# A change to a kernel

A Trainium2 kernel in raw Bass. Each change is traced through the code before it is run; then its result is given, and at the end why.

## The inputs

From the reference program:

~~~python
D_MODEL = 1024
BATCH = 1
SEQ = 1024
DEPTH = 1
DEC_BATCH = 8
DEC_SEQ = 1
PAST_LEN = 4096
PAGE_SIZE = 128
MLA_HEADS = 8
MLA_NOPE = 64
MLA_ROPE = 32
MLA_VDIM = 64
MLA_Q_RANK = 256
MLA_KV_RANK = 128
MLA_SCALE = (MLA_NOPE + MLA_ROPE) ** -0.5
ROPE_THETA = 10000.0
Q_BLOCK = 128
GLA_HEADS = 4
GLA_DK = 64
GLA_DV = 128
GLA_GATE_RANK = 16
GLA_TAU = 16.0
GLA_CHUNK = 64
MLA_WIDTH = MLA_HEADS * MLA_VDIM
GLA_WIDTH = GLA_HEADS * GLA_DV
MIX_WIDTH = MLA_WIDTH + GLA_WIDTH
IN_SPLITS = (MLA_Q_RANK, MLA_KV_RANK, MLA_ROPE, MLA_WIDTH, GLA_HEADS * GLA_DK, GLA_HEADS * GLA_DK, GLA_WIDTH, GLA_GATE_RANK, GLA_WIDTH)
IN_WIDTH = MLA_Q_RANK + MLA_KV_RANK + MLA_ROPE + MLA_WIDTH + 2 * GLA_HEADS * GLA_DK + GLA_WIDTH + GLA_GATE_RANK + GLA_WIDTH
DEEPNORM_ALPHA = (2 * DEPTH) ** 0.25
DEEPNORM_BETA = (8 * DEPTH) ** -0.25
NORM_EPS = 1e-6
kernel_name = "hybrid_mla_gla_deepnorm_adaln_step"
F32 = jnp.float32
~~~

The reference program's inputs, by name, type and shape:

~~~text
x_prompt: float32 [1, 1024, 1024]
x_sample: float32 [8, 1, 1024]
cache_kv_latent: float32 [1, 320, 128, 128]
cache_k_rope: float32 [1, 320, 128, 32]
state_gla: float32 [1, 8, 4, 64, 128]
page_table: int32 [8, 32]
c_prompt: float32 [1, 1024]
c_sample: float32 [8, 1024]
w_ada: float32 [1, 1024, 3072]
b_ada: float32 [1, 3072]
w_in: float32 [1, 1024, 2480]
q_norm_g: float32 [1, 256]
w_uq: float32 [1, 256, 768]
kv_norm_g: float32 [1, 128]
w_uk: float32 [1, 128, 8, 64]
w_uv: float32 [1, 128, 8, 64]
w_gate_up: float32 [1, 16, 256]
b_gate: float32 [1, 256]
gla_norm_g: float32 [1, 4, 128]
w_out: float32 [1, 1024, 1024]
ln_g: float32 [1, 1024]
ln_b: float32 [1, 1024]
~~~

## The kernel

This version passes the check below. Parts that the changes do not touch are left out, as marked.

~~~python
from contextlib import ExitStack
import numpy as np
import concourse.bass as bass
from concourse import mybir
F32 = mybir.dt.float32
F32R = mybir.dt.float32r
I32 = mybir.dt.int32
U8 = mybir.dt.uint8
# ... lines 9 to 14 stand in the diff
NB = 8
PAST, PAGE = 4096, 128
H, NOPE, ROPE, VD = 8, 64, 32, 64
QK = NOPE + ROPE
QR, KVR = 256, 128
GH, DK, DV, GR = 4, 64, 128, 16
W_CQ, W_CKV, W_KR, W_GM, W_GQ, W_GK, W_GV, W_GL, W_GG, W_END = (
# ... lines 22 to 27 left out
T = SEQ // P
# ... lines 29 to 35 left out
ROWS = 16
SUBS = PAGE // ROWS
PAGES = P // SUBS
HALVES = PAST // (P * ROWS)
NSTEPS = NB * HALVES
UNITS = 5
SPLITS = HALVES + 1
CN = 8448
NEG = -1.0e30
LN_EXP_SET = 6
def shape_constants():
# ... lines 47 to 69 left out
    t = np.stack([np.concatenate([cos, cos], 1), np.concatenate([-sin, sin], 1)], 1)
    c["rope"] = np.ascontiguousarray(
        t.reshape(T + 1, P, 2, ROPE).transpose(1, 0, 2, 3)).astype(np.float32)
    fold = np.zeros((P, 32), np.float32)
    for g in range(4):
# ... lines 75 to 81 stand in the diff
            g1[part + 32 * ch + NB, ch, :P] = 1
            for b in range(NB):
                g1[part + 32 * ch + b, ch, P + b] = 1
    c["pick"] = g1
    own = np.zeros((P, NB, NB), np.float32)
# ... lines 87 to 93 left out
def hybrid_step(nc, a, o):
    with ExitStack() as ctx:
        def sb(name, shape, dt=F32):
            return ctx.enter_context(nc.sbuf_tensor("s_" + name, shape, dt))
# ... lines 98 to 118 left out
        ident = sb("ident", [P, P])
        after = sb("after", [P, P])
# ... lines 121 to 126 left out
        near = sb("near", [P, 32])
        rope = sb("rope", [P, T + 1, 2, ROPE])
        fold = sb("fold", [P, 32])
# ... lines 130 to 136 stand in the diff
        w_gu = sb("w_gu", [GR + 1, GH * DK])
        g_q = sb("g_q", [P, QR])
        g_kv = sb("g_kv", [P, KVR])
        b_gt = sb("b_gt", [P, GH * DK])
        g_gla = sb("g_gla", [P, GH * DV])
        gain = sb("gain", [P, GH])
        modB = sb("modB", [P, 512])
# ... lines 144 to 146 left out
        banks = ctx.enter_context(nc.psum_tensor("banks", [P, 8, 512], F32))
        taken = [0]
        def carve(n, *dims, rows=P, at=None, region=None):
            region = C if region is None else region
            start = taken[0] if at is None else at
            taken[0] = start + n
            v = region[0:rows, start:start + n]
            if len(dims) > 1:
                names = "abcd"[:len(dims)]
                v = v.rearrange(f"p ({' '.join(names)}) -> p {' '.join(names)}",
                                **{k: d for k, d in zip(names, dims)})
            return v
# ... lines 159 to 167 left out
        taken[0] = 0
        carve(512, region=F)
# ... lines 170 to 202 left out
        taken[0] = 0
# ... lines 204 to 222 left out
        S = carve(2 * DV, 2, DV)
        assert taken[0] <= CN, taken[0]
        taken[0] = 0
# ... lines 226 to 231 left out
        LAT, RO = ROWS * KVR, ROWS * ROPE
        def slab(t):
            return z[:, t, W_GV:W_GV + SEQ]
# ... lines 235 to 237 left out
        PTb = [slab(t).rearrange("p (j s) -> p j s", j=T) for t in (5, 6, 7)]
        MLA_AT = 2 * LAT + 2 * RO
        taken[0] = MLA_AT
        QTb = [z[0:QK, 2, W_GV:W_GV + H * P].rearrange("p (h s) -> p h s", h=H), sb("qt1", [QK, H, P]),
               carve(H * P, H, P, rows=QK), sb("qt3", [QK, H, P])]
# ... lines 243 to 250 stand in the diff
        knT = carve(NB)
        s_cqn, s_ckvn, s_kr = zs[:, W_CQ:W_CKV], zs[:, W_CKV:W_KR], zs[:, W_KR:W_GM]
        s_cqT = carve(2 * 32, 2, 32)
# ... lines 254 to 256 left out
        krnT = carve(NB)
# ... lines 258 to 263 left out
        taken[0] = 0
# ... lines 265 to 269 left out
        taken[0] = LAT
# ... lines 271 to 282 left out
        zr = z_flat
        taken[0] = 3 * W_END
        lat = [carve(LAT, at=LAT * i) for i in range(2)]
        kro = [carve(RO, at=2 * LAT + RO * i) for i in range(2)]
        EARLY_SLABS = (1, 2)
        lat.append(None)
# ... lines 289 to 316 stand in the diff
        assert taken[0] <= W_END + W_GV
        taken[0] = W_END + W_GV + SEQ
        wt = carve(NB * SPLITS, NB, SPLITS, region=zr)
        nmin = carve(NB, region=zr)
        nm_all = carve(NB, region=zr)
# ... lines 322 to 341 left out
        gateP = carve(D, at=2 * LAT + D)
# ... lines 343 to 348 left out
        gateS = zs[:, 0:D]
# ... lines 350 to 361 left out
        chain_d = sem("chain_d")
# ... lines 363 to 428 left out
        qt_done = sem("qt_done")
# ... lines 430 to 432 left out
        p_ready = sem("p_ready")
        pn_ready = sem("pn_ready")
        pt_done = sem("pt_done")
        pt_copied = sem("pt_copied")
        pv_done = sem("pv_done")
        mixed = sem("mixed")
        def samp(name):
            return sem("samp_" + name)
        p_padded = samp("padded")
        p_pe = samp("pe_steps")
        PREP = {n: i + 1 for i, n in enumerate((
# ... lines 444 to 446 left out
        p_free = samp("bank_free")
        f_dm = samp("merge_steps")
# ... lines 449 to 452 left out
        p_tabs = samp("tabs")
# ... lines 454 to 460 left out
        p_dec = samp("dec")
        p_q4 = samp("q4")
        p_kz = samp("kz")
        p_qz = samp("qz")
        p_r4 = samp("r4")
# ... lines 466 to 472 stand in the diff
        f_pT = samp("f_pT")
        f_pTc = samp("f_pTc")
        f_o = samp("f_o")
        f_oc = samp("f_oc")
        f_w = samp("f_w")
# ... lines 478 to 480 left out
        gate_b = sem("gate_b")
        gate_bc = sem("gate_bc")
# ... lines 483 to 495 left out
        LAG = 2
# ... lines 497 to 500 left out
        STEPS = [(large, (turns[:v].count("L"),)) if turns[v] == "L" else
# ... lines 502 to 504 left out
        PAIRS = [(i, heads[-1] // 2, s) for s, (i, heads) in enumerate(STEPS) if heads[-1] % 2 == 1]
        N_PAIRS_OF_HEADS = len(PAIRS)
# ... lines 507 to 525 left out
        def groups(s):
            return sum((blocks_of(r) + 3) // 4 for r in range(s))
        HEAD, TAIL = 0, 1
# ... lines 529 to 543 left out
        def projected_before(at):
# ... lines 545 to 550 stand in the diff
            return banks[:, 4 + h % 2, P * (h // 2):P * (h // 2) + P]
# ... lines 552 to 577 left out
        lat_half_rows = a["cache_kv_latent"].rearrange("n (s r) d -> (n s) (r d)", r=ROWS // 2)
        kro_rows = a["cache_k_rope"].rearrange("n (s r) d -> (n s) (r d)", r=ROWS)
        block = ctx.enter_context(nc.Block())
        CONSTS = [
            (ident[:], a["c_ident"]), (after[:], a["c_after"]),
# ... lines 583 to 589 stand in the diff
            (gain[:], a["gla_norm_g"].rearrange("h v -> v h")),
            (g_q[:], a["q_norm_g"].to_broadcast([P, QR])),
            (g_kv[:], a["kv_norm_g"].to_broadcast([P, KVR])),
            (b_gt[:], a["b_gate"].to_broadcast([P, GH * DK])),
            (g_gla[:], a["gla_norm_g"].rearrange("h v -> (h v)").unsqueeze(0).to_broadcast([P, GH * DV])),
# ... lines 595 to 597 left out
        for half in range(2):
# ... lines 599 to 611 left out
        def _(sp):
# ... lines 613 to 669 left out
            with nc.allow_non_contiguous_dma(reason="page numbers"):
                tab = a["page_table"].rearrange("b (c g) -> g (b c)", g=PAGES)
                for g in range(PAGES):
                    sp.dma_start(pt_i[SUBS * g:SUBS * g + SUBS, :], tab[g:g + 1, :].to_broadcast([SUBS, NSTEPS])).then_inc(p_pt, 16)
            sp.wait_ge(p_out, 32)
            sp.wait_ge(S_out, 32)
            sp.dma_start(o_new[:, :, 0:KVR], o["kv_sample"][:, :, 0, :].to_broadcast([H, NB, KVR])).then_inc(p_rows, 16)
# ... lines 677 to 680 left out
            sp.wait_ge(p_free, PREP["kv3"])
# ... lines 682 to 687 left out
                sp.dma_start(w_out[:, k, :], w_out_rows[:, k, :]).then_inc(w_out_in, 16)
# ... lines 689 to 695 stand in the diff
            sp.dma_start(x_t[0:NB, :], a["x_sample"]).then_inc(xt_in, 16)
# ... lines 697 to 713 left out
        def _(pool):
# ... lines 715 to 751 left out
            def keys_of(pair):
                if pair < 2:
                    pool.wait_ge(p_pe, PREP["qlat"])
                else:
                    pool.wait_ge(p_pe, PREP["kv0"] + pair - 2)
                nc.gpsimd.tensor_tensor(s_kz[pair % 2], zs[:, W_GK:W_GV].unsqueeze(1).to_broadcast([NB, 2, 256]),
                                        own8[:, 2 * pair:2 * pair + 2].unsqueeze(2).to_broadcast([NB, 2, 256]), ALU.mult).then_inc(p_kz, 1)
            for n, i in enumerate(BLOCKS):
# ... lines 760 to 769 left out
                nc.gpsimd.tensor_tensor(q3, q3, r3, ALU.add).then_inc(q_roped, 1)
# ... lines 771 to 777 stand in the diff
                    nc.gpsimd.memset(s_qz, 0.0).then_inc(p_padded, 1)
                    pool.wait_ge(p_pt, 16 * PAGES)
                    pool.wait_ge(const_in, N_CONST)
                    nc.gpsimd.tensor_scalar(idx[:], pt_i[:], float(SUBS), sub[:, 0:1], ALU.mult, ALU.add).then_inc(p_idx, 1)
                    pool.wait_ge(p_idx, 1)
                    for half in range(2):
                        nc.gpsimd.tensor_scalar(idx_half[:, half, :], idx[:], 2.0, float(half), ALU.mult, ALU.add).then_inc(p_idx, 1)
# ... lines 785 to 790 stand in the diff
            pool.wait_ge(p_idx, 3)
            pool.wait_ge(qt_done, 2 * T)
# ... lines 793 to 799 left out
            pool.wait_ge(mixed, N_PAIRS_OF_HEADS - 3 * H // 2)
            for v in pTx:
                nc.gpsimd.memset(v, 0.0).then_inc(p_padded, 1)
            pool.wait_ge(pv_done, N_PAIRS_OF_HEADS)
            for n in range(3, UNITS):
                gather(n)
            for n in range(UNITS, NSTEPS):
                pool.wait_ge(f_o, n - UNITS + 1)
# ... lines 808 to 815 left out
        def _(act):
# ... lines 817 to 1039 left out
            def samples_piece(n):
# ... lines 1041 to 1065 left out
                if n == PREP["o"]:
                    act.wait_ge(p_free, n)
                    for h in range(GH):
                        nc.scalar.activation(s_junk[:, P * h:P * h + P], s_o[:, h % 2, P * (h // 2):P * (h // 2) + P], ACT.Square,
                                             accum_out=s_ss[:, h:h + 1]).then_inc(chain_a, 1)
# ... lines 1071 to 1076 left out
            def probabilities(s):
                act.wait_ge(mx_ready, s + 1)
                if s >= 3:
                    act.wait_ge(pt_done, groups(s - 2))
# ... lines 1081 to 1083 left out
                last.then_inc(p_ready, 1)
            def transposed_out(r):
                if r >= 3:
                    act.wait_ge(pv_done, pair_of(r - 3) + 1)
                for g in range((blocks_of(r) + 3) // 4):
                    n = min(4, blocks_of(r) - 4 * g)
                    act.wait_ge(pt_done, groups(r) + g + 1)
# ... lines 1091 to 1113 stand in the diff
                nc.scalar.activation(m_hi[t % 3], mixT[:, :, P * t:P * t + P], ACT.Copy).then_inc(m_hi_ready, 1)
            for s in range(len(STEPS) + LAG):
                if s == 2:
                    act.wait_ge(gated_T, T)
# ... lines 1118 to 1128 stand in the diff
                            probabilities(s)
                        if s == 0:
                            n_a = o_stats(T - 1)
                    if (s, place) in PROJECTED_AT:
                        q_half(*PROJECTED_AT[s, place])
                    if (s, place) in TURNED_AT:
# ... lines 1135 to 1172 stand in the diff
            act.wait_ge(sproj_done, NCH + 1)
            nc.scalar.activation(y_samples, banks[0:NB, 6:8, :].rearrange("p b n -> p (b n)"), ACT.Copy).then_inc(gate_bc, 1)
            def deviation(n, rows):
                act.wait_ge(y_var, n + 1)
                nc.scalar.activation(lr[0:rows, 0:1], bag[0:rows, 1:2], ACT.Ln, bias=eps_t[0:rows], scale=1.0).then_inc(chain_a, 1)
                act.wait_ge(chain_a, n_a + n + 1)
                nc.scalar.activation(lr[0:rows, 1:2], lr[0:rows, 0:1], ACT.Exp, scale=-0.5).then_inc(y_rstd, 1)
# ... lines 1180 to 1186 left out
        def _(dve):
# ... lines 1188 to 1302 left out
            n_d = 9
# ... lines 1304 to 1382 left out
            for t in range(2):
                gate_input(t)
                n_d = gate_parts(t)
                log_decay(t)
            n_d = scaled(0)
            gate_input(2)
            for k in range(T):
                if 1 <= k:
                    gate_out(k - 1)
                if k + 2 < T:
                    n_d = gate_parts(k + 2)
# ... lines 1394 to 1397 left out
                if 0 <= k + 1 < T:
                    n_d = scaled(k + 1)
# ... lines 1400 to 1421 left out
            def samples_piece(n):
# ... lines 1423 to 1433 left out
                if n == PREP["gate"]:
                    dve.wait_ge(p_pe, n)
                    nc.vector.tensor_tensor(s_zg, banks[0:NB, 7, 0:256], b_gt[r8], ALU.add).then_inc(p_free, 1)
                    dve.wait_ge(p_free, n)
# ... lines 1438 to 1440 left out
                if n == PREP["wT0"]:
                    dve.wait_ge(p_free, PREP["q1"])
                    sq3 = sq.rearrange("p (h e) -> p h e", h=H)[:, :, NOPE:QK]
                    rotate(sq3, sq_r.rearrange("p (h e) -> p h e", h=H), cs_s, sn_s, NB, n_d).then_inc(chain_d, 1)
                    dve.wait_ge(chain_d, n_d + 4)
# ... lines 1446 to 1450 left out
                    nc.vector.scalar_tensor_tensor(out=s_la, in0=s_zn, scalar=-1.0 / TAU, in1=s_zm, op0=ALU.mult, op1=ALU.add).then_inc(p_la, 1)
                if n == PREP["qT"]:
# ... lines 1453 to 1465 stand in the diff
                    nc.vector.tensor_scalar(nm[0:H, :, HALVES], banks[0:H, 7, 0:NB], -1.0, None, ALU.mult).then_inc(p_free, 1)
                if n == PREP["T2"]:
                    dve.wait_ge(p_pe, n)
                    nc.vector.tensor_copy(s_decT, banks[:, 7, 0:16].rearrange("p (k b) -> p k b", k=2)).then_inc(p_free, 1)
                    dve.wait_ge(p_padded, 5)
# ... lines 1471 to 1473 left out
                if PREP["kv0"] <= n <= PREP["kv3"]:
                    dve.wait_ge(p_pe, n)
                    dve.wait_ge(p_state_in, 32)
                    dve.wait_ge(p_free, PREP["T2"])
                    for b in range(2 * (n - PREP["kv0"]), 2 * (n - PREP["kv0"]) + 2):
                        for hp in range(2):
                            c0 = 256 * (b % 2) + P * hp
                            last = nc.vector.scalar_tensor_tensor(out=state[:, b, hp, :], in0=state[:, b, hp, :], scalar=s_decT[:, hp, b:b + 1],
                                                                  in1=banks[:, 7, c0:c0 + P], op0=ALU.mult, op1=ALU.add)
                    last.then_inc(p_free, 1)
                if n == PREP["o0"]:
                    nc.vector.tensor_tensor(s_gg, zs[:, W_GG:W_END], g_gla[r8], ALU.mult).then_inc(chain_d, 1)
                    used = 1
                if n == PREP["T3"]:
                    dve.wait_ge(p_pe, n)
                    nc.vector.tensor_copy(mixTs[:, 4:8, 0:NB], banks[:, 7, 0:32].rearrange("p (k b) -> p k b", k=4)).then_inc(p_free, 1)
                return n_d + used
            def samples_gated():
                dve.wait_ge(p_r4, 1)
                dve.wait_ge(chain_d, n_d)
# ... lines 1494 to 1497 left out
            def largest_scores(s):
# ... lines 1499 to 1501 left out
                if i >= PAIRED:
                    diag = score_of(s, 0)[:, P * i:P * i + P]
                    nc.vector.tensor_tensor(diag, diag, future[:], ALU.add).then_inc(chain_d, 1)
                    dve.wait_ge(chain_d, n_d + 1)
                    nc.vector.tensor_reduce(nmx[:, c:c + 1], score_of(s, 0), AX_X, ALU.max, negate=True).then_inc(mx_ready, 1)
                else:
                    diag = banks[:, 2 * (s % 2):2 * (s % 2) + 2, P * i:P * i + P]
                    nc.vector.tensor_tensor(diag, diag, future[:].unsqueeze(1).to_broadcast([P, 2, P]), ALU.add).then_inc(chain_d, 1)
                    dve.wait_ge(chain_d, n_d + 1)
                    nc.vector.tensor_reduce(nmx[:, c:c + 2], banks[:, 2 * (s % 2):2 * (s % 2) + 2, 0:P * (i + 1)], AX_X, ALU.max,
                                            negate=True).then_inc(mx_ready, 1)
                return n_d + 1
            def normalised(s):
                c, nh = 2 * (s % 4), len(STEPS[s][1])
                dve.wait_ge(p_ready, s + 1)
                nc.vector.reciprocal(rinv[:, c:c + nh], rsum[:, c:c + nh]).then_inc(chain_d, 1)
                dve.wait_ge(chain_d, n_d + 1)
                for u in range(nh):
# ... lines 1520 to 1525 stand in the diff
            for s in range(len(STEPS) + 5):
                for p in range(N_PAIRS_OF_HEADS):
                    if s == mixed_at(p):
                        mix(p)
                if piece_at(s, HEAD):
                    n_d = samples_piece(piece_at(s, HEAD))
                if 0 < s < len(STEPS):
                    n_d = largest_scores(s)
                if 1 <= s <= len(STEPS):
                    n_d = normalised(s - 1)
# ... lines 1536 to 1539 left out
                if piece_at(s, TAIL):
# ... lines 1541 to 1571 stand in the diff
            dve.wait_ge(chain_d, n_d)
            nc.vector.tensor_copy(gbc.rearrange("x (j q) -> x j q", q=H), gmin.unsqueeze(1).to_broadcast([NB, P // H, H])).then_inc(f_dm, 1)
            dve.wait_ge(p_pe, PREP["gT"])
# ... lines 1575 to 1584 stand in the diff
            n_d += 2
            dve.wait_ge(chain_d, n_d)
            for f in range(2):
                nc.vector.tensor_scalar(o_q[:, f, :], banks[:, 6 + f, 0:KVR], rden[:, f:f + 1], None, ALU.mult).then_inc(f_dm, 1)
            dve.wait_ge(p_pe, PREP["oT"])
            nc.vector.tensor_copy(oT_lat, banks[:, 6, 256:512].rearrange("p (f x) -> p f x", f=2)).then_inc(f_dm, 1)
            dve.wait_ge(p_pe, PREP["v"])
            nc.vector.tensor_tensor(mixTs[:, 0:4, 0:NB], banks[:, 7, 256:288].rearrange("p (k b) -> p k b", k=4), s_gmT, ALU.mult).then_inc(f_mix, 1)
            def low_mixed(t):
                dve.wait_ge(m_hi_ready, t + 1)
                for half in range(2):
                    part = slice(4 * half, 4 * half + 4)
                    nc.vector.tensor_tensor(m_lo[t % 3][half], mixT[:, part, P * t:P * t + P], m_hi[t % 3][:, part, :], ALU.subtract).then_inc(m_lo_ready, 1)
# ... lines 1598 to 1660 left out
        def _(pe):
# ... lines 1662 to 1828 left out
            def near_products(t, levels):
# ... lines 1830 to 1835 left out
                for n in levels:
                    for hp in range(2):
                        for g in range(4):
                            for par in range(2):
                                rows, c0 = slice(64 * par, 64 * par + 64), P * hp + 32 * g
# ... lines 1841 to 1846 left out
            def far_products(t):
                if t > 0:
                    pe.wait_ge(gated_ready, t)
                for hp in range(2):
                    for par in range(2):
                        rows, c0 = slice(64 * par, 64 * par + 64), P * hp
                        nc.tensor.matmul(banks[0:64, 4 + par, 256 + 64 * hp:320 + 64 * hp], xs[rows, 0, c0:c0 + 64], xs[rows, 0, c0 + 64:c0 + 128],
                                         start=True, stop=True)
                for hp in range(2):
                    for blk in range(2):
                        for par in range(2):
                            rows, c0, at = slice(64 * par, 64 * par + 64), P * hp + 64 * blk, 96 - 32 * blk
# ... lines 1859 to 2047 left out
            def samples_piece(n):
# ... lines 2049 to 2067 left out
                if n in (PREP["wT0"], PREP["wT1"]):
                    for h in range(4):
                        c0 = NOPE * (4 * (n - PREP["wT0"]) + h)
# ... lines 2071 to 2077 left out
                if n == PREP["qlat"]:
                    for h in range(H):
# ... lines 2080 to 2087 stand in the diff
                        last = nc.tensor.transpose(banks[:, 7, NB * q:NB * q + NB], s_la[:, P * q:P * q + P], i8)
                if PREP["kv0"] <= n <= PREP["kv3"]:
                    pair = n - PREP["kv0"]
                    pe.wait_ge(p_kz, pair + 1)
                    for b in range(2):
                        for h in range(GH):
                            rows = slice(64 * (h % 2), 64 * (h % 2) + 64)
                            c0 = 256 * b + P * (h // 2)
# ... lines 2096 to 2112 left out
            def weights_turned(r):
                pe.wait_ge(pn_ready, r + 1)
                for g in range((blocks_of(r) + 3) // 4):
                    k0 = groups(r) + g
                    if k0 >= 2:
                        pe.wait_ge(pt_copied, k0 - 1)
                    for b in range(4 * g, min(4 * g + 4, blocks_of(r))):
                        last = nc.tensor.transpose(banks[:, 4 + k0 % 2, P * (b % 4):P * (b % 4) + P], Pm[r % 3][:, P * b:P * b + P], ident[:])
                    last.then_inc(pt_done, 1)
            def bank_of_queries(at):
                if pieces_before(at):
                    pe.wait_ge(p_free, pieces_before(at))
            def piece(at):
# ... lines 2126 to 2144 stand in the diff
                if 0 < s < len(STEPS):
                    head_scores(s)
                if s == 2:
# ... lines 2148 to 2157 stand in the diff
                            r = s - LAG
                            if s == len(STEPS):
                                products(N_PAIRS_OF_HEADS - 2)
# ... lines 2161 to 2169 left out
                        q_transpose(*TURNED_AT[s, place])
# ... lines 2171 to 2205 stand in the diff
                pe.wait_ge(wo_hi, k + 1)
                if k == 0:
# ... lines 2208 to 2223 left out
            def all_rows(t):
# ... lines 2225 to 2227 left out
                for k, q in turns:
                    out, cols = banks[:, out_bank(t) + q, :], slice(512 * q, 512 * q + 512)
                    nc.tensor.matmul(out, m_hi[t % 3][:, k, :], w_out_hi[k][:, cols], start=(k == 0), stop=False)
                    nc.tensor.matmul(out, m_hi[t % 3][:, k, :], w_out_lo[:, k, cols], start=False, stop=False)
                    last = nc.tensor.matmul(out, low_part(t, k), w_out_hi[k][:, cols], start=False, stop=(k == KT - 1))
# ... lines 2233 to 2272 stand in the diff
            high_rows(0, 1)
            high_rows(0, 2)
            pe.wait_ge(f_dm, MERGE["selw"])
            pe.wait_ge(f_oc, NSTEPS)
# ... lines 2277 to 2286 left out
            pe.wait_ge(f_dm, MERGE["oq"])
# ... lines 2288 to 2347 left out
~~~

## The check

Each version is built for the chip and then run in the instruction-level simulator with its race detector on. The run must end, and the outputs must be finite and agree with the reference within bounds. A version can fail by a data race, a semaphore race, a deadlock, NaN or inf, wrong values, a read of memory that it has not written, or a refusal by the build. The simulator fills memory that was never written with NaN and refuses most reads of bytes that still belong to an earlier tile. The race detector takes semaphore waits and drains, with what follows from them, as order. Queue order serves between TensorE's matmuls and transposes, except in the row-tile case below; on another engine it does not order a compute instruction's write after an earlier compute instruction's read, whatever the distance. It also counts as data races, when nothing orders them, two engines on one PSUM bank and 32-partition quadrant, reads included; two matmuls from different row tiles of one tiling mode into one bank and quadrant; and two Pool instructions in which different Q7 cores both read or both write the same 16 partitions, the cores being counted from each operand's start partition. A wait on an engine's compute instruction covers its earlier compute instructions. Most reads of SBUF or PSUM bytes last written under another tensor's name are refused, padding included.

## Change 1, to the kernel above

~~~diff
--- before.py
+++ after.py
@@ -9,6 +9,7 @@
 ALU = mybir.AluOpType
 ACT = mybir.ActivationFunctionType
 AX_X = mybir.AxisListType.X
+AX_XY = mybir.AxisListType.XY
 P = 128
 D = 1024
 SEQ = 1024
@@ -75,7 +76,9 @@
         for b in range(NB):
             fold[32 * g + b, b] = 1
     c["fold"] = fold
-    c["sel"] = (r[:, None] % H == np.arange(32)[None, :] % H).astype(np.float32)
+    own_head = (r[:, None] % 32 < H) & (r[:, None] % H == np.arange(32)[None, :] % H)
+    floor = np.where(r[:, None] % 32 < H, 3 * NEG, -NEG)
+    c["sel"] = np.concatenate([own_head, floor], 1).astype(np.float32)
     g1 = np.zeros((P, 2, P + 32), np.float32)
     for ch in range(2):
         for part in (0, 64):
@@ -130,7 +133,8 @@
         own = sb("own", [P, NB, NB])
         own8 = sb("own8", [NB, NB])
         sub = sb("sub", [P, 1])
-        sel = sb("sel", [P, 32])
+        sel_floor = sb("sel", [P, 33])
+        sel, floor = sel_floor[:, 0:32], sel_floor[:, 32:33]
         F, F_parts, w_uq = in_turn(("front", [P, 2 * H * QK], F32), ("front_parts", [P, 2 * H * QK], F32R), ("w_uq", [P, 2, H * QK], F32))
         w_uk = sb("w_uk", [P, H * NOPE])
         w_uv = sb("w_uv", [P, H * VD])
@@ -243,8 +247,9 @@
         nmx = carve(8)
         rsum = carve(8)
         rinv = carve(8)
-        qlw = carve(NB * 56, NB, 56)
-        qrw = carve(NB * 32, NB, 32)
+        q_lat = carve(NB * H + 24)
+        q_tiles = carve(NB * 5 * H + 24)
+        nm_own = carve(NB * SPLITS, NB, SPLITS)
         o_new = carve(NB * (KVR + 1), NB, KVR + 1, rows=H)
         s_gmT = carve(4 * NB, 4, NB)
         nm = carve(NB * SPLITS, NB, SPLITS)
@@ -289,28 +294,33 @@
         kro.append(w_uq[:].rearrange("p k n -> p (k n)")[:, 0:RO])
         FIRST_KEYS = (3, 5)
         taken[0] = 3 * W_END
-        pTx = [carve(4 * 4 * 40, 4, 4, 40, region=zr)]
-        p_s = [carve(P, region=zr) for _ in range(2)]
+        pTx = [carve(ROWS * 32, ROWS, 32, region=zr)]
+        p_s = carve(4 * P, region=zr)
         pick = carve(2 * (P + 32), 2, P + 32, region=zr)
         assert taken[0] <= FIRST_KEYS[0] * W_END + W_GV
         taken[0] = 4 * W_END
-        pTx.append(carve(4 * 4 * 40, 4, 4, 40, region=zr))
+        pTx.append(carve(ROWS * 32, ROWS, 32, region=zr))
+        taken[0] = 4 * W_END + 640
         lat.append(carve(LAT, region=zr))
         kro.append(carve(RO, region=zr))
-        kroT1 = carve(4 * P, 4, P, region=zr)
+        kroT1 = carve(RO, region=zr)
         assert taken[0] <= FIRST_KEYS[1] * W_END + W_GV
         taken[0] = FIRST_KEYS[1] * W_END + W_GV + SEQ
         lat.append(carve(LAT, region=zr))
         kro.append(carve(RO, region=zr))
-        latT1 = carve(4 * 512, 4, 512, region=zr)
+        latT1 = carve(LAT, region=zr)
         assert taken[0] <= T * W_END, taken[0]
-        kroT0 = z[:, 0, W_GM:W_GQ].rearrange("p (g s) -> p g s", g=4)
-        def latT(n, j):
-            return slab(FIRST_KEYS[j // 2])[:, 512 * (j % 2):512 * (j % 2) + 512] if n % 2 == 0 else latT1[:, j, :]
+        kroT = [z[:, 0, W_GM:W_GQ], kroT1]
+        def latT(n, half):
+            return slab(FIRST_KEYS[half]) if n % 2 == 0 else latT1[:, SEQ * half:SEQ * half + SEQ]
+        def rows_of(n, half):
+            return slab(EARLY_SLABS[half]) if n % UNITS == 2 else lat[n % UNITS][:, SEQ * half:SEQ * half + SEQ]
+        def tile_queries(b, k):
+            c0 = H * (5 * b + k)
+            return q_tiles[:, c0:c0 + 32]
         def cached(n, r):
             u, c0 = n % UNITS, KVR * r
             return slab(EARLY_SLABS[c0 // SEQ])[:, c0 % SEQ:c0 % SEQ + KVR] if u == 2 else lat[u][:, c0:c0 + KVR]
-        kroT = [kroT0, kroT1]
         taken[0] = W_GQ
         o_all = carve(NB * HALVES * (KVR + 1), NB, HALVES, KVR + 1, region=zr)
         selw = carve(NB * SPLITS * 32, NB, SPLITS, 32, region=zr)
@@ -466,7 +476,7 @@
         p_gl = samp("gl")
         f_in = [samp(f"f_in{i}") for i in range(UNITS)]
         f_T = samp("f_T")
-        f_Tc = samp("f_Tc")
+        p_tiles = samp("tiles")
         f_sc = samp("f_sc")
         f_mx = samp("f_mx")
         f_p = samp("f_p")
@@ -545,6 +555,7 @@
             return 2 + sum(1 for other in PROJECTED_AT if other < at)
         def turned_before(at):
             return 2 + sum(1 for other in TURNED_AT if other < at)
+        GATES_AT = (3, 5, 7, 9)
         def out_bank(t):
             return (4, 0, 2)[t % 3]
         def gla_out(h):
@@ -583,7 +594,7 @@
             (future[:], a["c_future"]), (pairs_f, a["c_pairs"]), (rope[:], a["c_rope"]),
             (near[:], a["c_near"]),
             (own[:], a["c_own"]), (own8[:], a["c_own8"]), (sub[:], a["c_sub"]),
-            (sel[:], a["c_sel"]),
+            (sel_floor[:], a["c_sel"]),
             (w_uk[:], a["w_uk"].rearrange("r h n -> r (h n)")),
             (w_uv[:], a["w_uv"].rearrange("r h n -> r (h n)")),
             (w_gu[0:GR, :], a["w_gate_up"]), (w_gu[GR:GR + 1, :], a["b_gate"]),
@@ -689,7 +700,7 @@
             sp.wait_ge(mixed, N_PAIRS_OF_HEADS)
             sp.dma_start(pick, a["c_pick"]).then_inc(p_tabs, 16)
             sp.wait_ge(f_o, NSTEPS)
-            sp.wait_ge(gate_b, 2)
+            sp.wait_ge(gate_b, 4)
             sp.dma_start(g_ln, a["ln_g"].to_broadcast([P, D])).then_inc(ln_in, 16)
             sp.dma_start(b_ln, a["ln_b"].to_broadcast([P, D])).then_inc(ln_in, 16)
             sp.wait_ge(f_mix, 1)
@@ -771,7 +782,7 @@
                 if n == 0:
                     pool.wait_ge(state_done, T)
                     pool.wait_ge(near_in, T)
-                    for v in (s_cqT, qlw, qrw):
+                    for v in (s_cqT, q_lat, q_tiles):
                         nc.gpsimd.memset(v, 0.0).then_inc(p_padded, 1)
                     nc.gpsimd.memset(nm[:, :, HALVES], -NEG).then_inc(p_padded, 1)
                 if n == 3:
@@ -785,6 +796,11 @@
                 if n == 6:
                     keys_of(0)
                     keys_of(1)
+                    pool.wait_ge(p_free, PREP["qlat"])
+                    for g in range(4):
+                        for k in range(4):
+                            nc.gpsimd.tensor_copy(q_tiles[32 * g:32 * g + 32, 0:NB * 5 * H].rearrange("p (b k h) -> p b k h", b=NB, k=5)[:, :, k, :],
+                                                  q_lat[32 * k:32 * k + 32, 0:NB * H].rearrange("p (b h) -> p b h", b=NB)).then_inc(p_tiles, 1)
                 if n == 7:
                     keys_of(2)
                     keys_of(3)
@@ -1091,23 +1107,23 @@
                     nc.scalar.activation(PTb[r % 3][:, 4 * g:4 * g + n, :],
                                          banks[:, 4 + (groups(r) + g) % 2, 0:P * n].rearrange("p (j q) -> p j q", j=n),
                                          ACT.Copy).then_inc(pt_copied, 1)
-            def turned(n, j):
-                return {(0, 4): 7, (1, 0): 5, (1, 1): 6}.get((n, j), 5 * n + j + 1)
-            def keys_out(n, j):
-                act.wait_ge(f_T, turned(n, j))
-                if n >= 2:
-                    act.wait_ge(f_sc, n - 1)
-                if j < 4:
-                    nc.scalar.activation(latT(n, j), banks[:, j, :], ACT.Copy).then_inc(f_Tc, 1)
-                else:
-                    nc.scalar.activation(kroT[n % 2], banks[:, 4, :].rearrange("p (g t) -> p g t", g=4), ACT.Copy).then_inc(f_Tc, 1)
             def weights(n):
                 act.wait_ge(f_mx, n + 1)
+                if n >= 1:
+                    act.wait_ge(f_pT, n)
+                b, c = divmod(n, HALVES)
+                nc.scalar.activation(p_s.rearrange("p (r g y) -> p g r y", r=4, g=4), banks[:, 0:4, 0:P].rearrange("p g (r y) -> p g r y", r=4),
+                                     ACT.Exp, bias=nm[:, b, c:c + 1], accum_out=o_all[:, b, c, KVR:KVR + 1]).then_inc(f_p, 1)
+            def weights_out(n):
+                act.wait_ge(f_pT, n + 1)
                 if n >= 2:
-                    act.wait_ge(f_pT, n - 1)
+                    act.wait_ge(f_o, n - 1)
+                nc.scalar.activation(pTx[n % 2].rearrange("p (g r) q -> p r g q", g=4)[:, :, :, 0:H],
+                                     banks[:, 6, :].rearrange("p (r g q) -> p r g q", r=4, g=4)[:, :, :, 0:H], ACT.Copy).then_inc(f_pTc, 1)
+            def values_out(n):
                 b, c = divmod(n, HALVES)
-                nc.scalar.activation(p_s[n % 2], banks[:, 5, 0:P], ACT.Exp, bias=nm[:, b, c:c + 1],
-                                     accum_out=o_all[:, b, c, KVR:KVR + 1]).then_inc(f_p, 1)
+                act.wait_ge(f_o, n + 1)
+                nc.scalar.activation(o_all[:, b, c, 0:KVR], banks[:, 7, 0:KVR], ACT.Copy).then_inc(f_oc, 1)
             def high_out(k):
                 nc.scalar.activation(w_out_hi[k], w_out[:, k, :], ACT.Copy).then_inc(wo_hi, 1)
             def high_mixed(t):
@@ -1118,11 +1134,6 @@
                     act.wait_ge(S_out, 32)
                 for place in (HEAD, TAIL):
                     if place == TAIL:
-                        if s == len(STEPS):
-                            act.wait_ge(qt_done, 2 * T)
-                        if s >= len(STEPS):
-                            for j in range(2):
-                                keys_out(0, 2 * (s - len(STEPS)) + j)
                         if s >= LAG:
                             transposed_out(s - LAG)
                         if s < len(STEPS):
@@ -1135,38 +1146,41 @@
                         qt_half(*TURNED_AT[s, place])
                     if piece_at(s, place):
                         n_a = samples_piece(piece_at(s, place))
-            keys_out(0, 4)
             act.wait_ge(mixed, N_PAIRS_OF_HEADS)
-            for j in range(5):
-                keys_out(1, j)
-            weights(0)
+            act.wait_ge(p_padded, 7)
             for n in range(NSTEPS):
-                if n + 2 < NSTEPS:
-                    for j in range(5):
-                        keys_out(n + 2, j)
-                if n + 1 < NSTEPS:
-                    weights(n + 1)
-                if n == NSTEPS - 4:
+                weights(n)
+                if n > 0:
+                    values_out(n - 1)
+                weights_out(n)
+                for q in range(2):
+                    if n == GATES_AT[q] + 1:
+                        act.wait_ge(gate_b, q + 1)
+                        nc.scalar.activation(gateP[:, 512 * q:512 * q + 512], banks[:, 4 + q, :], ACT.Copy).then_inc(gate_bc, 1)
+                    if n == GATES_AT[2 + q] + 1:
+                        act.wait_ge(gate_b, q + 3)
+                        nc.scalar.activation(gateS[:, 512 * q:512 * q + 512], banks[0:NB, 4 + q, :], ACT.Copy).then_inc(gate_bc, 1)
+                if n == NSTEPS - 5:
                     high_mixed(0)
                 if n == NSTEPS - 3:
                     act.wait_ge(w_out_in, 16 * KT)
                     act.wait_ge(f_o, 13)
-                    act.wait_ge(f_sc, 15)
-                    for k in range(4):
+                    for k in range(2):
                         high_out(k)
                 if n == NSTEPS - 2:
+                    act.wait_ge(f_sc, 15)
+                    for k in range(2, 4):
+                        high_out(k)
+                if n == NSTEPS - 1:
                     act.wait_ge(f_o, 14)
                     high_out(4)
                     high_out(5)
                     act.wait_ge(f_o, 15)
                     high_out(6)
+                    values_out(n)
                     high_out(7)
             act.wait_ge(f_dm, MERGE["d"])
             nc.scalar.activation(wt, wt, ACT.Exp).then_inc(f_w, 1)
-            act.wait_ge(gate_b, 2)
-            for q in range(2):
-                nc.scalar.activation(gateP[:, 512 * q:512 * q + 512], banks[:, q, :], ACT.Copy).then_inc(gate_bc, 1)
-                nc.scalar.activation(gateS[:, 512 * q:512 * q + 512], banks[0:NB, 2 + q, :], ACT.Copy).then_inc(gate_bc, 1)
             high_mixed(1)
             act.wait_ge(f_o, NSTEPS)
             high_mixed(2)
@@ -1453,13 +1467,12 @@
                     dve.wait_ge(p_pe, n)
                     dve.wait_ge(p_padded, 4)
                     nc.vector.tensor_copy(s_ql, banks[0:NOPE, 7, 0:64].rearrange("p (h b) -> p h b", h=H))
-                    for r in range(4):
-                        last = nc.vector.tensor_copy(qrw[32 * r:32 * r + 32, :, H * r:H * r + H],
-                                                     banks[32 * r:32 * r + 32, 7, 64:128].rearrange("p (h b) -> p b h", h=H))
-                    last.then_inc(p_free, 1)
+                    nc.vector.tensor_copy(q_tiles[:, 0:NB * 5 * H].rearrange("p (b k h) -> p b k h", b=NB, k=5)[:, :, 4, :],
+                                          banks[:, 7, 64:128].rearrange("p (h b) -> p b h", h=H)).then_inc(p_free, 1)
                 if n == PREP["qlat"]:
                     dve.wait_ge(p_pe, n)
-                    nc.vector.tensor_copy(qlw[:, :, 24:24 + H], banks[:, 7, 0:64].rearrange("p (h b) -> p b h", h=H)).then_inc(p_free, 1)
+                    nc.vector.tensor_copy(q_lat[:, 0:NB * H].rearrange("p (b h) -> p b h", b=NB),
+                                          banks[:, 7, 0:64].rearrange("p (h b) -> p b h", h=H)).then_inc(p_free, 1)
                 if n == PREP["init"]:
                     dve.wait_ge(p_pe, n)
                     nc.vector.memset(o_new[:, :, KVR:KVR + 1], 1.0)
@@ -1520,6 +1533,15 @@
                     last = nc.vector.tensor_scalar(weights_of(s, u), weights_of(s, u), rinv[:, c + u:c + u + 1], None, ALU.mult)
                 last.then_inc(pn_ready, 1)
                 return n_d + 1
+            def keys_turned(n, half):
+                dve.wait_ge(f_in[n % UNITS], (48 if n % UNITS == 2 else 32) * (n // UNITS + 1))
+                if n >= 2:
+                    dve.wait_ge(f_sc, n - 1)
+                nc.vector.transpose(latT(n, half), rows_of(n, half)).then_inc(f_T, 1)
+            def rotary_turned(n):
+                if n >= 2:
+                    dve.wait_ge(f_sc, n - 1)
+                nc.vector.transpose(kroT[n % 2], kro[n % UNITS]).then_inc(f_T, 1)
             n_d = largest_scores(0)
             gla_mixed(T - 2)
             state_next(T - 1)
@@ -1541,31 +1563,30 @@
                     n_d = samples_piece(piece_at(s, TAIL))
                 if s == PIECES_AT[PREP["o"] - 1][0] + 1:
                     samples_gated()
+                if s == len(STEPS):
+                    dve.wait_ge(pt_done, groups(len(STEPS) - LAG))
+                    keys_turned(0, 0)
+                if s == len(STEPS) + 1:
+                    dve.wait_ge(pv_done, N_PAIRS_OF_HEADS - 1)
+                    rotary_turned(0)
+                    keys_turned(0, 1)
             def largest(n):
                 b, c = divmod(n, HALVES)
                 dve.wait_ge(f_sc, n + 1)
-                nc.vector.tensor_reduce(nm[:, b, c:c + 1], banks[:, 5, 0:P], AX_X, ALU.max, negate=True).then_inc(f_mx, 1)
-            def weights_out(n):
-                dve.wait_ge(f_pT, n + 1)
-                if n >= 2:
-                    dve.wait_ge(f_o, n - 1)
-                nc.vector.tensor_copy(pTx[n % 2][:, :, :, 0:H],
-                                      banks[:, 6, 0:P].rearrange("p (g r q) -> p g r q", g=4, r=4)).then_inc(f_pTc, 1)
-            def values_out(n):
-                b, c = divmod(n, HALVES)
-                dve.wait_ge(f_o, n + 1)
-                nc.vector.tensor_copy(o_all[:, b, c, 0:KVR], banks[:, 7, 0:KVR]).then_inc(f_oc, 1)
+                nc.vector.tensor_reduce(nm[:, b, c:c + 1], banks[:, 0:4, 0:P], AX_XY, ALU.max, negate=True).then_inc(f_mx, 1)
             dve.wait_ge(mixed, N_PAIRS_OF_HEADS)
-            largest(0)
-            dve.wait_ge(p_padded, 7)
             for n in range(NSTEPS):
-                weights_out(n)
                 if n + 1 < NSTEPS:
-                    largest(n + 1)
-                if n + 1 == NSTEPS:
-                    dve.wait_ge(f_mx, NSTEPS)
-                    nc.vector.tensor_reduce(nmin, nm, AX_X, ALU.min).then_inc(f_dm, 1)
-                values_out(n)
+                    keys_turned(n + 1, 0)
+                    rotary_turned(n + 1)
+                largest(n)
+                if n + 1 < NSTEPS:
+                    keys_turned(n + 1, 1)
+            dve.wait_ge(f_mx, NSTEPS)
+            nc.vector.tensor_scalar(nm_own, nm, floor, None, ALU.max).then_inc(chain_d, 1)
+            n_d += 1
+            dve.wait_ge(chain_d, n_d)
+            nc.vector.tensor_reduce(nmin, nm_own, AX_X, ALU.min).then_inc(f_dm, 1)
             dve.wait_ge(p_pe, PREP["minT"])
             nc.vector.tensor_reduce(gmin, banks[0:NB, 6, 256:256 + P].rearrange("x (j q) -> x q j", q=H), AX_X, ALU.min).then_inc(chain_d, 1)
             n_d += 1
@@ -1575,10 +1596,10 @@
             nc.vector.tensor_copy(nm_all, banks[:, 6, 384:384 + NB]).then_inc(chain_d, 1)
             n_d += 1
             dve.wait_ge(chain_d, n_d)
-            nc.vector.tensor_tensor(wt, nm_all.unsqueeze(2).to_broadcast([P, NB, SPLITS]), nm, ALU.subtract).then_inc(f_dm, 1)
+            nc.vector.tensor_tensor(wt, nm_all.unsqueeze(2).to_broadcast([P, NB, SPLITS]), nm_own, ALU.subtract).then_inc(f_dm, 1)
             dve.wait_ge(f_w, 1)
             nc.vector.tensor_tensor(selw, wt.unsqueeze(3).to_broadcast([P, NB, SPLITS, 32]),
-                                    sel[:].unsqueeze(1).unsqueeze(1).to_broadcast([P, NB, SPLITS, 32]), ALU.mult).then_inc(f_dm, 1)
+                                    sel.unsqueeze(1).unsqueeze(1).to_broadcast([P, NB, SPLITS, 32]), ALU.mult).then_inc(f_dm, 1)
             dve.wait_ge(p_pe, PREP["sum"])
             for f in range(2):
                 nc.vector.reciprocal(rden[:, f:f + 1], banks[:, 6 + f, KVR:KVR + 1]).then_inc(chain_d, 1)
@@ -2080,8 +2101,8 @@
                         last = nc.tensor.matmul(banks[:, 7, NB * h:NB * h + NB], w_ukT[:, h, :], s_ql[:, h, :], start=True, stop=True)
                 if n == PREP["init"]:
                     for b in range(NB):
-                        nc.tensor.matmul(banks[0:32, 7, b:b + 1], qlw[:, b, 24:56], knT[:, b:b + 1], start=True, stop=False)
-                        last = nc.tensor.matmul(banks[0:32, 7, b:b + 1], qrw[:, b, :], krnT[:, b:b + 1], start=False, stop=True)
+                        nc.tensor.matmul(banks[0:32, 7, b:b + 1], q_lat[:, H * b:H * b + 32], knT[:, b:b + 1], start=True, stop=False)
+                        last = nc.tensor.matmul(banks[0:32, 7, b:b + 1], tile_queries(b, 4)[0:32, :], krnT[0:32, b:b + 1], start=False, stop=True)
                 if n == PREP["T2"]:
                     pe.wait_ge(p_dec, 1)
                     for q in range(2):
@@ -2126,19 +2147,6 @@
                 pe.wait_ge(qp_copied, projected_before(at))
                 pe.wait_ge(qt_copied, turned_before(at))
                 samples_piece(piece_at(*at))
-            def keys_transposed(n, j):
-                pe.wait_ge(f_in[n % UNITS], (48 if n % UNITS == 2 else 32) * (n // UNITS + 1))
-                if n >= 1:
-                    pe.wait_ge(f_Tc, 5 * (n - 1) + j + 1)
-                for r in range(4):
-                    last = nc.tensor.transpose(banks[:, j, P * r:P * r + P], cached(n, 4 * j + r), ident[:])
-                last.then_inc(f_T, 1)
-            def rotary_transposed(n):
-                if n >= 1:
-                    pe.wait_ge(f_Tc, 5 * n)
-                for g in range(4):
-                    last = nc.tensor.transpose(banks[:, 4, P * g:P * g + P], kro[n % UNITS][:, P * g:P * g + P], ident[:])
-                last.then_inc(f_T, 1)
             for s in range(len(STEPS) + LAG):
                 if s == 1:
                     pe.wait_ge(S_ready, 2 * T)
@@ -2148,10 +2156,6 @@
                     gated_columns(T - 1)
                 for place in (HEAD, TAIL):
                     if place == TAIL:
-                        if s >= len(STEPS):
-                            pe.wait_ge(p_ready, s - 1)
-                            for j in range(2):
-                                keys_transposed(0, 2 * (s - len(STEPS)) + j)
                         if s == LAG + 1:
                             pe.wait_ge(mix_copied, T)
                         if s >= LAG:
@@ -2171,35 +2175,40 @@
                     if piece_at(s, place):
                         piece((s, place))
             def scores(n):
-                pe.wait_ge(f_Tc, 5 * n + 5)
+                pe.wait_ge(f_T, 3 * n + 3)
                 if n >= 1:
                     pe.wait_ge(f_p, n)
-                for r in range(4):
-                    for g in range(4):
-                        nc.tensor.matmul(banks[32 * g:32 * g + 32, 5, 0:P], qlw[:, n // HALVES, 24 - H * r:56 - H * r],
-                                         latT(n, g)[:, P * r:P * r + P], start=(r == 0), stop=False)
-                for g in range(4):
-                    last = nc.tensor.matmul(banks[32 * g:32 * g + 32, 5, 0:P], qrw[:, n // HALVES, :], kroT[n % 2][:, g, :], start=False, stop=True)
+                for k in range(5):
+                    for c in range(4):
+                        for g in range(4):
+                            rows = slice(32 * g, 32 * g + 32)
+                            if k < 4:
+                                keys = latT(n, c // 2).rearrange("p (r k y) -> p r k y", r=SUBS, k=4)[rows, 4 * (c % 2):4 * (c % 2) + 4, k, :]
+                            else:
+                                keys = kroT[n % 2][rows, P * c:P * c + P]
+                            last = nc.tensor.matmul(banks[32 * c:32 * c + 32, g, 0:P], tile_queries(n // HALVES, k)[rows, :], keys,
+                                                    start=(k == 0), stop=(k == 4))
                 last.then_inc(f_sc, 1)
             def weights_transposed(n):
                 pe.wait_ge(f_p, n + 1)
                 if n >= 1:
                     pe.wait_ge(f_pTc, n)
-                nc.tensor.transpose(banks[:, 6, 0:P], p_s[n % 2], ident[:]).then_inc(f_pT, 1)
+                for r in range(4):
+                    last = nc.tensor.transpose(banks[:, 6, P * r:P * r + P], p_s[:, P * r:P * r + P], ident[:])
+                last.then_inc(f_pT, 1)
             def weighted(n):
                 pe.wait_ge(f_pTc, n + 1)
                 if n >= 1:
                     pe.wait_ge(f_oc, n)
                 for r in range(4):
                     for g in range(4):
-                        window = pTx[n % 2][:, g, :, :].rearrange("p r q -> p (r q)")[:, 32 * r:32 * r + 32]
-                        last = nc.tensor.matmul(banks[32 * g:32 * g + 32, 7, 0:KVR], window,
+                        last = nc.tensor.matmul(banks[32 * g:32 * g + 32, 7, 0:KVR], pTx[n % 2][:, 4 * g + r, :],
                                                 cached(n, 4 * g + r), start=(r == 0), stop=(r == 3))
                 last.then_inc(f_o, 1)
             def gates_of_prompt(q):
-                return nc.tensor.matmul(banks[:, q, :], pick[:, q, 0:P], modB[:], start=True, stop=True)
+                return nc.tensor.matmul(banks[:, 4 + q, :], pick[:, q, 0:P], modB[:], start=True, stop=True)
             def gates_of_samples(q):
-                return nc.tensor.matmul(banks[0:32, 2 + q, :], pick[:, q, P:P + 32], modB[:], start=True, stop=True)
+                return nc.tensor.matmul(banks[0:32, 4 + q, :], pick[:, q, P:P + 32], modB[:], start=True, stop=True)
             def low_part(t, k):
                 return m_lo[t % 3][k // 4][:, k % 4, :]
             def high_rows(t, k):
@@ -2233,40 +2242,30 @@
                     if t == T - 1 and (k, q) == (KT - 1, 0):
                         last.then_inc(y_proj, 1)
                 last.then_inc(y_proj, 1)
-            def all_transposed(n):
-                for j in range(4):
-                    keys_transposed(n, j)
-                rotary_transposed(n)
-            for j in range(2):
-                keys_transposed(1, j)
-            pe.wait_ge(pt_copied, groups(len(STEPS)))
-            rotary_transposed(0)
             products(N_PAIRS_OF_HEADS - 1)
+            pe.wait_ge(p_ready, len(STEPS))
+            pe.wait_ge(p_tiles, 16)
+            scores(0)
             pe.wait_ge(mixed, N_PAIRS_OF_HEADS)
             pe.wait_ge(p_free, PIECES)
-            for j in range(2, 4):
-                keys_transposed(1, j)
-            rotary_transposed(1)
-            scores(0)
             for n in range(NSTEPS):
-                if n + 2 < NSTEPS:
-                    all_transposed(n + 2)
-                if n == NSTEPS - 2:
-                    pe.wait_ge(p_tabs, 16)
-                    pe.wait_ge(f_Tc, 5 * NSTEPS)
-                    gates_of_prompt(0)
-                if n == NSTEPS - 1:
-                    gates_of_samples(0)
                 weights_transposed(n)
                 if n + 1 < NSTEPS:
                     scores(n + 1)
-                if n == NSTEPS - 2:
-                    gates_of_prompt(1).then_inc(gate_b, 1)
                 if n == NSTEPS - 1:
-                    gates_of_samples(1).then_inc(gate_b, 1)
+                    pe.wait_ge(f_pTc, NSTEPS)
                     pe.wait_ge(f_dm, MERGE["min"])
                     nc.tensor.transpose(banks[0:NB, 6, 256:256 + P], nmin, ident[:]).then_inc(p_pe, 1)
                 weighted(n)
+                for q in range(2):
+                    if n == GATES_AT[q]:
+                        pe.wait_ge(p_tabs, 16)
+                        pe.wait_ge(pt_copied, groups(len(STEPS)))
+                        gates_of_prompt(q).then_inc(gate_b, 1)
+                    if n == GATES_AT[2 + q]:
+                        pe.wait_ge(gate_bc, q + 1)
+                        gates_of_samples(q).then_inc(gate_b, 1)
+            pe.wait_ge(gate_bc, 4)
             high_rows(0, 0)
             pe.wait_ge(f_dm, MERGE["gmin"])
             nc.tensor.transpose(banks[:, 6, 384:384 + NB], gbc, ident[0:NB, 0:NB]).then_inc(p_pe, 1)
~~~

### Trace

1. The diff, hunk by hunk.
- `AX_XY` is added. `c["sel"]` becomes [P, 33] with `floor` as its last column. `sel_floor` replaces `sel`, and the constant's DMA follows it.
- `qlw`/`qrw` become `q_lat` (88 columns) and `q_tiles` (344 columns). `nm_own` is added.
- `pTx` becomes [P,16,32] and `p_s` becomes one 512-column buffer. `kroT1` and `latT1` become flat, and `rows_of` and `tile_queries` are new.
- Semaphores: `f_Tc` goes, `p_tiles` comes, and `gate_b` is now awaited at 4. `GATES_AT` is (3,5,7,9).
- Pool memsets `q_lat` and `q_tiles`, and at n == 6 makes 16 copies from `q_lat` into `q_tiles`.
- ACT loses `keys_out`. It gains `weights_out`, `values_out` and early gate copies from banks 4 and 5.
- DVE writes the k=4 query tiles in the `qT` piece and `q_lat` in the `qlat` piece, turns keys by 32x32 transpose, and reduces banks 0 to 3.
- PE: the `init` piece reads `q_lat` and `tile_queries(b, 4)[0:32, :]`. `scores` uses row tiles over banks 0 to 3, and the weights are transposed into four parts of bank 6.

2. Are the turned keys in the order that `scores` reads? `latT` holds 32x32 blocks of 1024 columns, viewed as (r=8, k=4, y=32). Block (r, k) at partition 32g+i holds dimension 32k+i of the key on partition 32g+y. For c=0 the slice is rows 0..3 of half 0. For c=3 it is rows 4..7 of half 1, which are cached rows 12..15. `q_tiles[32g+i, b, k, h]` comes from `q_lat[32k+i, b, h]`, so the contraction runs over matching dimensions. For rotary, `kroT` block r has partition i as its dimension, and P*c spans rows 4c..4c+3. The values match.

3. Do two row tiles share a bank? The output is `banks[32 * c:32 * c + 32, g, 0:P]` and the rows start at 32g, so bank g only ever sees row tile g. Each bank and quadrant is opened by k=0 with start, and by k=4 it closes. No conflict arises inside `scores`.

4. Do the weights survive the new layout? `p_s` column r*128+g*32+y holds key partition 32g+y of row 4c+r, with queries on partition 32c+q. After the transpose, bank 6 column 128r+32c+q goes to `pTx[4c+r, q]`. `weighted` reads `4 * g + r` against `cached(n, 4 * g + r)`. Columns 8..31 of `pTx` are zero from the memsets, awaited by `act.wait_ge(p_padded, 7)`. Order holds both ways: `weights(n)` waits `f_pT >= n`, and the transposes wait `f_p >= n+1` and `f_pTc >= n`.

5. Do the unused rows disturb the merge? On partitions with r%32 >= 8, `floor` is 1e30, so `nm_own` is at least 1e30. The minimum therefore ignores them, and the exponent of about -1e30 gives 0. On own rows the floor is -3e30 and changes nothing. Rows 32..39 in the last split hold 1e30 from the memset, and also give 0.

6. Does the main loop stall? `f_T` is 3 after tile 0 and 6 after tile 1. `scores(n)` waits 3n+3. `keys_turned(n+1, ...)` waits `f_sc >= n` for n+1 >= 2, and scores(n-1) was issued before it. `largest(n)` then needs f_sc n+1. For n=0, DVE turns part of tile 1 while PE runs scores(0). At n=15 nothing further is turned. `values_out(n-1)` on ACT precedes `weights_out(n)`, and it needs f_o n, which PE gives in `weighted(n-1)`. No cycle appears.

7. Gates: `gate_b` is raised at n=3,5,7,9, and ACT copies at 4,6,8,10. PE waits `gate_bc >= q+1` before reusing bank 4+q, and at last 4. The prompt copies give 1 and 2, the samples' give 3 and 4, so the counts agree.

8. Who writes `q_tiles`, and who reads it early? The memset is the third `p_padded`. DVE waits `p_padded` at 4 before writing the k=4 columns in `qT`, and raises `p_free`. Pool then waits `pool.wait_ge(p_free, PREP["qlat"])` and copies k=0..3 for every b. The memset and the copies use different cores on partitions 32 and up, but this chain through DVE orders them. `scores(0)` waits `p_tiles` at 16.

9. What does the other reader, `init`, touch? `tile_queries(b, 4)` starts at column 8*(5b+4) = 40b+32 and is 32 wide. For b=0 it covers columns 32..63: 32..39 are (b=0, k=4), and 40..63 are (b=1, k=0), (b=1, k=1) and (b=1, k=2). For b=3 it covers 152..183, of which 160..183 belong to b=4. For b=7 it covers 312..343, and the tail is padding. So for b=0..6 the stationary operand on partitions 0..31 includes columns that Pool writes in the g=0, k=0..2 copies.

10. Is that read ordered with those writes? `init` follows `qlat`, since it consumes `q_lat`. Its printed gates in `piece` are `p_free` through `bank_of_queries`, `qp_copied` and `qt_copied`; it does not wait on `p_tiles`. Pool's gate is `p_free` at `PREP["qlat"]`, the same DVE increment that releases `init`. Pool's earlier wait, in `keys_of(0)` and `keys_of(1)`, is `p_pe` at `qlat`, not `init`. After the one DVE increment, both sides are free.

11. Could another chain order it? PE after Pool would need `q_roped` of block 7, raised after the copies, to reach PE through a q transpose between `qlat` and `init`. The tables placing those pieces are left out. Pool after PE would need a Pool wait on `init` or later before the copies. The first such printed wait is kv0 in `keys_of(2)`, at n == 7, after the copies. The stale or new columns only feed output rows 8..31, which are unread, so values survive. The overlapping read and write remain.

12. A second look at the copies: source and destination partitions differ, but the 16 copies all start at a multiple of 32 with the same two cores, so they agree among themselves. Block 7's full-width Pool work touches other bytes, which by the check's rule on Q7 cores does not by itself clear it of a collision with the copies.

13. Weighing: layout, merge and loop counts hold. The first fault met is in the samples' preparation: the PE `init` matmuls read 24 neighbouring `q_tiles` columns on partitions 0..31 while Pool fills them, released by the same `p_free` value. Only an unseen piece table could order them. The forecast is a reported data race.

Verdict before the run: it fails with a data race (chance of passing: 22 in 100).

### Result

The version failed with a data race.

~~~text
RaceCondition: Single-core race (core 0)
WRITE(s_temps) without proper synchronization with prior op READ(s_temps) which is PE instruction #3036, but this WRITE is only synchronized with PE instructions through #3022.
Prior Instruction I-7061 :  PE Matmult out=[dt.float32@banks_set+3584:[[4096, 32], [1, 1]]] in=[dt.float32@s_temps_set+7880:[[8448, 32], [1, 1]], dt.float32@s_temps_set+6288:[[8448, 32], [1, 32]]] start_tensor_calc=False stop_tensor_calc=True tile_size=(32, 32) tile_position=(0, 0) 
Current Instruction I-353 :  PL TensorCopy wait:S[samp_bank_free]>=8 out=[dt.float32@s_temps_set+6256:[[8448, 32], [40, 8], [1, 8]]] in=[dt.float32@s_temps_set+6168:[[8448, 32], [1, 64]]]  update:S[samp_tiles]++1
~~~

## Why change 1 failed

Another version passed the same check. Against the failing version (the hunks that bear on the fault; 2 others are left out):

~~~diff
--- before.py
+++ after.py
@@ -796,11 +796,6 @@
                 if n == 6:
                     keys_of(0)
                     keys_of(1)
-                    pool.wait_ge(p_free, PREP["qlat"])
-                    for g in range(4):
-                        for k in range(4):
-                            nc.gpsimd.tensor_copy(q_tiles[32 * g:32 * g + 32, 0:NB * 5 * H].rearrange("p (b k h) -> p b k h", b=NB, k=5)[:, :, k, :],
-                                                  q_lat[32 * k:32 * k + 32, 0:NB * H].rearrange("p (b h) -> p b h", b=NB)).then_inc(p_tiles, 1)
                 if n == 7:
                     keys_of(2)
                     keys_of(3)
@@ -1497,6 +1492,12 @@
                 if n == PREP["o0"]:
                     nc.vector.tensor_tensor(s_gg, zs[:, W_GG:W_END], g_gla[r8], ALU.mult).then_inc(chain_d, 1)
                     used = 1
+                if PREP["qlat"] <= n < PREP["qlat"] + 4:
+                    k = n - PREP["qlat"]
+                    dve.wait_ge(p_free, PREP["qlat"])
+                    for g in range(4):
+                        nc.vector.tensor_copy(q_tiles[32 * g:32 * g + 32, 0:NB * 5 * H].rearrange("p (b k h) -> p b k h", b=NB, k=5)[:, :, k, :],
+                                              q_lat[32 * k:32 * k + 32, :].rearrange("p (b h) -> p b h", b=NB)).then_inc(p_tiles, 1)
                 if n == PREP["T3"]:
                     dve.wait_ge(p_pe, n)
                     nc.vector.tensor_copy(mixTs[:, 4:8, 0:NB], banks[:, 7, 0:32].rearrange("p (k b) -> p k b", k=4)).then_inc(p_free, 1)
@@ -2101,8 +2102,8 @@
                         last = nc.tensor.matmul(banks[:, 7, NB * h:NB * h + NB], w_ukT[:, h, :], s_ql[:, h, :], start=True, stop=True)
                 if n == PREP["init"]:
                     for b in range(NB):
-                        nc.tensor.matmul(banks[0:32, 7, b:b + 1], q_lat[:, H * b:H * b + 32], knT[:, b:b + 1], start=True, stop=False)
-                        last = nc.tensor.matmul(banks[0:32, 7, b:b + 1], tile_queries(b, 4)[0:32, :], krnT[0:32, b:b + 1], start=False, stop=True)
+                        nc.tensor.matmul(banks[0:H, 7, b:b + 1], q_lat[:, H * b:H * b + H], knT[:, b:b + 1], start=True, stop=False)
+                        last = nc.tensor.matmul(banks[0:H, 7, b:b + 1], tile_queries(b, 4)[0:32, 0:H], krnT[0:32, b:b + 1], start=False, stop=True)
                 if n == PREP["T2"]:
                     pe.wait_ge(p_dec, 1)
                     for q in range(2):
~~~

The message names a Pool write of `q_tiles` that is not ordered after a PE read. `q_lat` starts at 6168 and is 88 wide, so `q_tiles` starts at 6256.

PE I-7061 is the b=0 matmul on `tile_queries(b, 4)[0:32, :]`. It reads columns 32..63 (6288 onward) on 32 partitions. Only 32..39 are the k=4 queries; 40..47, 48..55 and 56..63 are the k=0, 1, 2 slots of b=1. I-353 writes the k=0 slots, 40b..40b+7, so its b=1 slot overlaps at 40..47. Its wait `pool.wait_ge(p_free, PREP["qlat"])` (>=8) covers PE only through #3022, while the read is #3036.

The rule is the message's and the check's: a write by another engine needs a wait that covers the earlier read. The cure for this pair is the narrowed operand `tile_queries(b, 4)[0:32, 0:H]`: columns 40b+32..40b+39 are never a copy's target. Moving the copies to DVE would not remove the overlap alone, since the k=0 copies still follow the same `p_free` value (not run).

On a chip the overlap is real but harmless to results by the code: each stationary column feeds one output row, the stray ones feed rows 8..31, and `nm[0:H, :, HALVES]` is taken from `banks[0:H, 7, 0:NB]`. Either old zeros or new queries there change nothing used.

The trace in hindsight. Steps 9 and 10 decided it: 40b+32 with width 32 gives 32..63 for b=0 and 312..343 for b=7, and one `p_free` value frees both sides. The message confirms the pair, and settles step 11's doubt: nothing unseen ordered them. One detail of step 10 is false: `piece` does not call `bank_of_queries`; by the line numbers its whole body is printed, and its own waits are `qp_copied` and `qt_copied` alone. Where `init` waits for `p_free` is in left-out lines. Step 11's placing of q transposes and step 12's "touches other bytes" rested on left-out lines. Step 11's claim that values survive is supported by the code but no run of this version shows it. The printed hunks of the passing version leave the layout, merge and gate code traced in steps 2 to 7 as it is apart from the copies into `q_tiles`, and that version passed; two of its hunks are not shown.

To carry over. When a padded 32-wide operand window is moved into a buffer whose neighbouring columns another engine fills, list every column the window covers for each b, and find a wait that orders that fill with each wide read, even where the extra outputs are unused.
